# A change to a kernel

A Trainium2 kernel in Tile for eight cores. Each change is traced through the code before it is run; then its result is given, and at the end why.

## The inputs

From the reference program:

~~~python
D_MODEL = 1024
BATCH = 1
SEQ = 1024
DEPTH = 1
RET_HEADS = 8
RET_DK = 64
RET_DV = 128
RET_CHUNK = 128
ROPE_BASE = 10000.0
SB_HEADS = 8
SB_DH = 64
SB_BLOCK = 128
PEER_HEADS = 8
N_KEYS = 128
N_EXPERTS = N_KEYS * N_KEYS
PEER_TOPK = 16
PEER_DKEY = 256
PEER_CHUNK = 128
EPS = 1e-6
RET_QK = RET_HEADS * RET_DK
RET_V = RET_HEADS * RET_DV
SB_W = SB_HEADS * SB_DH
IN_SIZES = (RET_QK, RET_QK, RET_V, RET_V, SB_W, SB_W, SB_W, D_MODEL, D_MODEL)
IN_WIDTH = sum(IN_SIZES)
kernel_name = 'hybrid_retention_stickbreak_peer'
_drawn_inputs = setup_float32
def setup_float32(seed: int = 0) -> dict:
    key = jax.random.key(0)
    ks = jax.random.split(key, 17)
    f = jnp.float32
    nrm = lambda k, shape, s: jax.random.normal(k, shape, f) * s
    gain = lambda k, shape: 1.0 + 0.02 * jax.random.normal(k, shape, f)
    return {
        'x': jax.random.normal(ks[0], (BATCH, SEQ, D_MODEL), f),
        'norm_attn': gain(ks[1], (DEPTH, D_MODEL)),
        'w_in': nrm(ks[2], (DEPTH, D_MODEL, IN_WIDTH), D_MODEL ** -0.5),
        'ret_q_norm': gain(ks[3], (DEPTH, RET_DK)),
        'ret_k_norm': gain(ks[4], (DEPTH, RET_DK)),
        'ret_group_norm': gain(ks[5], (DEPTH, RET_V)),
        'sb_q_norm': gain(ks[6], (DEPTH, SB_DH)),
        'sb_k_norm': gain(ks[7], (DEPTH, SB_DH)),
        'w_branch_ret': nrm(ks[8], (DEPTH, RET_V, D_MODEL), RET_V ** -0.5),
        'w_branch_sb': nrm(ks[9], (DEPTH, SB_W, D_MODEL), SB_W ** -0.5),
        'w_out': nrm(ks[10], (DEPTH, D_MODEL, D_MODEL), D_MODEL ** -0.5),
        'norm_ffn': gain(ks[11], (DEPTH, D_MODEL)),
        'peer_w_q': nrm(ks[12], (DEPTH, D_MODEL, PEER_HEADS * PEER_DKEY), D_MODEL ** -0.5),
        'peer_sub_keys_1': nrm(ks[13], (DEPTH, N_KEYS, PEER_DKEY // 2), (PEER_DKEY // 2) ** -0.5),
        'peer_sub_keys_2': nrm(ks[14], (DEPTH, N_KEYS, PEER_DKEY // 2), (PEER_DKEY // 2) ** -0.5),
        'peer_u': nrm(ks[15], (DEPTH, N_EXPERTS, D_MODEL), D_MODEL ** -0.5),
        'peer_v': nrm(ks[16], (DEPTH, N_EXPERTS, D_MODEL), PEER_HEADS ** -0.5),
    }
def setup_float32(seed=0):
    import zlib
    import numpy as np
    out = dict(_drawn_inputs(seed))
    spreads = {}
    factors = {'ret_q_norm': 3.516,
     'ret_k_norm': 11.625,
     'ret_group_norm': 10.359,
     'sb_q_norm': 22.538,
     'sb_k_norm': 25.818,
     'norm_ffn': 9.863}
    for name, (base, spread) in spreads.items():
        noise = np.random.default_rng([zlib.crc32(name.encode()), seed]).standard_normal(out[name].shape)
        drawn = base * np.exp(spread * noise) if base else spread * noise
        out[name] = __import__('jax').numpy.asarray(drawn.astype(out[name].dtype))
    for name, factor in factors.items():
        out[name] = (out[name] * factor).astype(out[name].dtype)
    return out
def setup_inputs():
    return {k: jnp.asarray(v).astype(jnp.bfloat16) for k, v in setup_float32(0).items()}
~~~

## The kernel

This version passes the check below.

~~~python
import numpy as np
from concourse import mybir
import concourse.bass as bass
from concourse.kernels.custom_comms.mesh import tile_mesh_allgather_device, tile_mesh_alltoall_device
F32, F16, BF, I32 = mybir.dt.float32, mybir.dt.float16, mybir.dt.bfloat16, mybir.dt.int32
AF = mybir.ActivationFunctionType
OP = mybir.AluOpType
AX = mybir.AxisListType
GROUPS = [list(range(8))]
EPS = 1e-6
NEG = -3.0e38
COUNTS = [16 // (a + 1) for a in range(16)]
OFFS = np.cumsum([0] + COUNTS).tolist()
NCAND = OFFS[16]
QK_SECTIONS = ((0, 64, 0), (3072, 64, 64), (512, 64, 128), (3584, 64, 192))
V_SECTIONS = ((1024, 128, 256), (4096, 64, 384))
GATE_SECTIONS = ((2048, 128, 0), (4608, 128, 128), (5632, 128, 256))
def input_shard_spec():
    experts = (None, ("core_a", "core_b", "hbm"), None)
    return {"peer_u": experts, "peer_v": experts}
def tables():
    n = np.arange(128)
    half = np.arange(32, dtype=np.float32)
    freqs = (10000.0 ** (-half / 32)).astype(np.float32)
    ang = np.arange(1024, dtype=np.float32)[:, None] * freqs[None, :]
    cos, sin = np.cos(ang.astype(np.float64)), np.sin(ang.astype(np.float64))
    rope = np.concatenate([cos, cos, -sin, sin], axis=1).reshape(8, 128, 128).transpose(1, 0, 2).reshape(128, 1024)
    ident = np.eye(128)
    slot = np.broadcast_to(np.repeat(np.arange(16), 16), (128, 256))
    c16 = np.concatenate([rope, slot], axis=1).astype(np.float16)
    later = -(n[:, None] > n[None, :]).astype(np.float32)
    cbf = np.concatenate([ident, later, -np.ones((128, 128)), n[:, None] < n[None, :]], axis=1).astype(np.float32)
    code = np.concatenate([[a * 16 + b for b in range(COUNTS[a])] for a in range(16)])
    ci = np.concatenate([np.broadcast_to(n, (128, 128)), np.broadcast_to(code, (128, NCAND))], axis=1).astype(np.int32)
    heads = np.zeros((8, 128, 258), np.float64)
    for h in range(8):
        lg = np.log1p(-np.exp2(-5.0 - h))
        diff = n[None, :] - n[:, None]
        heads[h, :, 0:128] = np.where(diff >= 0, np.exp(lg * np.maximum(diff, 0)), 0.0)
        heads[h, :, 128:256] = np.exp(lg * (n + 1.0))[None, :]
        heads[h, :, 256] = np.exp(lg * (127.0 - n))
        heads[h, :, 257] = np.exp(lg * 128)
    iota8 = np.broadcast_to(n[:, None], (128, 128, 8)).reshape(128, 1024).astype(np.float16)
    return ident.astype(np.float16), c16, cbf, ci, heads.astype(np.float32), iota8
def kernel(tc, ins, outs):
    nc = tc.nc
    id_np, c16_np, cbf_np, ci_np, heads_np, iota8_np = tables()
    import ml_dtypes
    id_d = nc.inline_tensor(id_np, name="tab_ident")
    c16_d = nc.inline_tensor(c16_np, name="tab_half")
    cbf_d = nc.inline_tensor(cbf_np.astype(ml_dtypes.bfloat16), name="tab_bf")
    ci_d = nc.inline_tensor(ci_np, name="tab_int")
    heads_d = nc.inline_tensor(heads_np, name="tab_heads")
    iota8_d = nc.inline_tensor(iota8_np, name="tab_iota")
    pid = nc.sync.partition_id()
    V, S, T, G = nc.vector, nc.scalar, nc.tensor, nc.gpsimd
    def act(out, in_, func=AF.Copy, **kw):
        return S.activation(out, in_, func, **kw)
    def behind(later_inst, first_inst):
        info = mybir.DependencyInfo(mybir.DependencyClass.NoSync, mybir.DependencyReason.DATA)
        tc.add_manual_dep(later_inst.ins, first_inst.ins.name, info, reason="activation table order")
    P = tc.alloc_tile_pool(name="keep", bufs=1)
    PS1 = tc.alloc_tile_pool(name="ps1", bufs=1, space=bass.MemoryType.PSUM, reuse_waits="tile")
    UP = tc.alloc_tile_pool(name="experts", bufs=1)
    S1 = tc.alloc_tile_pool(name="first", bufs=1, reuse_waits="tile")
    def bank(tag, bufs, dtype=F32, shape=None):
        return PS1.tile(shape or [128, 512], dtype, name="p" + tag, tag=tag, bufs=bufs)
    ident = P.tile([128, 128], F16, name="ident")
    xown = P.tile([128, 1024], BF, name="xown")
    ga = P.tile([128, 8], BF, name="ga")
    gf = P.tile([128, 8], BF, name="gf")
    epsc = P.tile([128, 1], F32, name="epsc")
    V.memset(epsc[:], EPS)
    wt = S1.tile([128, 8, 448], BF, name="wt", tag="wt")
    wg = S1.tile([128, 8, 384], BF, name="wg")
    xall = P.tile([128, 8, 1024], F16, name="wbs", tag="wbs")
    c16 = P.tile([128, 1280], F16, name="c16")
    rope = c16[:, 0:1024].rearrange("p (i c) -> p i c", i=8)
    slot = c16[:, 1024:1280]
    def load_w(wt, sections):
        out = []
        for off, n, dst in sections:
            src = ins["w_in"][0, :, bass.ds(pid * n + off, n)].rearrange("(k p) c -> p k c", p=128)
            out.append(nc.sync.dma_start(out=wt[:, :, dst:dst + n], in_=src))
        return out
    nc.sync.dma_start(out=xown[:], in_=ins["x"][0, bass.ds(pid * 128, 128), :])
    nc.sync.dma_start(out=ident[:], in_=id_d[:])
    nc.sync.dma_start(out=ga[:], in_=ins["norm_attn"][0].rearrange("(k p) -> p k", p=128))
    load_w(wt, QK_SECTIONS)
    nc.sync.dma_start(out=c16[:], in_=c16_d[:])
    gains = S1.tile([128, 2, 64], BF, name="gains")
    for j, name in enumerate(("ret_q_norm", "ret_k_norm")):
        nc.sync.dma_start(out=gains[:, j:j + 1, :], in_=ins[name][0:1, :].partition_broadcast(128))
    load_w(wt, V_SECTIONS)
    S.preload_act_table_set("natural_log_exp_and_others")
    xs = S1.tile([128, 1024], F16, name="xs", tag="xs", bufs=2)
    xo = S1.tile([128, 1024], F16, name="xo", tag="xs", bufs=2)
    ss = S1.tile([128, 4], F32, name="ss")
    V.scalar_tensor_tensor(out=xs[:, 0:512], in0=xown[:, 0:512], scalar=1.0, in1=xown[:, 0:512], op0=OP.mult, op1=OP.mult,
                           accum_out=ss[:, 0:1])
    act(xs[:, 512:1024], xown[:, 512:1024], AF.Square, accum_out=ss[:, 1:2])
    V.tensor_tensor(out=ss[:, 2:3], in0=ss[:, 0:1], in1=ss[:, 1:2], op=OP.add)
    act(ss[:, 3:4], ss[:, 2:3], AF.Ln, scale=1.0 / 1024, bias=epsc[:])
    act(ss[:, 3:4], ss[:, 3:4], AF.Exp, scale=-0.5)
    pts = [bank("M", 2, F16, [128, 4, 128]) for _ in range(2)]
    for n in range(2):
        sl = slice(512 * n, 512 * n + 512)
        V.tensor_scalar(out=xs[:, sl], in0=xown[:, sl], scalar1=ss[:, 3:4], scalar2=None, op0=OP.mult)
    for n in range(2):
        for k in range(4):
            o = 512 * n + 128 * k
            T.transpose(pts[n][:, k], xs[:, o:o + 128], ident[:])
        V.tensor_tensor(out=xo[:, 512 * n:512 * n + 512].rearrange("p (k t) -> p k t", k=4), in0=pts[n][:],
                        in1=ga[:, 4 * n:4 * n + 4].unsqueeze(2).to_broadcast([128, 4, 128]), op=OP.mult)
    tile_mesh_allgather_device(tc, xall[:], xo[:], "R P F -> S P R F", replica_groups=GROUPS)
    held = []
    hd = S1.tile([128, 258], F32, name="hd")
    held.append(nc.sync.dma_start(out=hd[:], in_=heads_d[bass.ds(pid, 1)].rearrange("o p c -> (o p) c")))
    gq2 = S1.tile([128, 2], BF, name="gq2")
    V.memset(gq2[:], 1.0)
    for j, name in enumerate(("sb_q_norm", "sb_k_norm")):
        held.append(nc.sync.dma_start(out=gq2[64:128, j:j + 1], in_=ins[name][0].rearrange("(p o) -> p o", o=1)))
    cbf = P.tile([128, 512], BF, name="cbf")
    held.append(nc.sync.dma_start(out=cbf[:], in_=cbf_d[:]))
    identb, later, nones, smask = (cbf[:, 128 * j:128 * j + 128] for j in range(4))
    held += load_w(wg, GATE_SECTIONS)
    ggn = S1.tile([128, 1, 128], BF, name="ggn")
    held.append(nc.sync.dma_start(out=ggn[:], in_=ins["ret_group_norm"][0:1, bass.ds(pid * 128, 128)].partition_broadcast(128)))
    ci = P.tile([128, 128 + NCAND], I32, name="ci")
    held.append(nc.sync.dma_start(out=ci[:], in_=ci_d[:]))
    keys = P.tile([128, 2, 128], BF, name="keys")
    held.append(nc.sync.dma_start(out=keys[:, 0], in_=ins["peer_sub_keys_1"][0]))
    held.append(nc.sync.dma_start(out=keys[:, 1], in_=ins["peer_sub_keys_2"][0]))
    held.append(nc.sync.dma_start(out=gf[:], in_=ins["norm_ffn"][0].rearrange("(k p) -> p k", p=128)))
    def after(inst, first):
        info = mybir.DependencyInfo(mybir.DependencyClass.Sync, mybir.DependencyReason.DATA)
        tc.add_manual_dep(inst.ins, first.ins.name, info, reason="keep the DMA queue short")
    ra = S1.tile([128, 8, 2, 64], F16, name="ra")
    rb = S1.tile([128, 8, 2, 64], F16, name="rb")
    V.tensor_scalar(out=gains[:, 1], in0=gains[:, 1], scalar1=0.125, scalar2=None, op0=OP.mult)
    G.tensor_tensor(out=ra[:], in0=rope[:, :, 0:64].unsqueeze(2).to_broadcast([128, 8, 2, 64]),
                    in1=gains[:].unsqueeze(1).to_broadcast([128, 8, 2, 64]), op=OP.mult)
    for h in range(2):
        G.tensor_tensor(out=rb[:, :, :, 32 * h:32 * h + 32],
                        in0=rope[:, :, 64 + 32 * h:96 + 32 * h].unsqueeze(2).to_broadcast([128, 8, 2, 32]),
                        in1=gains[:, :, 32 - 32 * h:64 - 32 * h].unsqueeze(1).to_broadcast([128, 8, 2, 32]), op=OP.mult)
    gcol = S1.tile([128, 1], F32, name="gcol")
    V.memset(gcol[:], 1.0)
    V.tensor_scalar(out=gcol[64:128], in0=gq2[64:128, 0:1], scalar1=0.125, scalar2=None, op0=OP.mult)
    V.tensor_tensor(out=gcol[:], in0=gcol[:], in1=gq2[:, 1:2], op=OP.mult)
    ggh = S1.tile([128, 1, 128], F16, name="ggh")
    V.tensor_scalar(out=ggh[:], in0=ggn[:], scalar1=0.5, scalar2=None, op0=OP.mult)
    def rsqrt_steps(out, in_, scale, n):
        a = S1.tile([128, n], F32, name="rq_a", tag="rq_a")
        t = S1.tile([128, n], F32, name="rq_t", tag="rq_t")
        steps = [
            lambda: V.tensor_scalar(out=a[:], in0=in_, scalar1=scale, scalar2=EPS, op0=OP.mult, op1=OP.add),
            lambda: V.tensor_scalar(out=t[:].bitcast(I32), in0=a[:].bitcast(I32), scalar1=1, scalar2=None,
                                    op0=OP.logical_shift_right),
            lambda: V.tensor_scalar(out=out.bitcast(I32), in0=t[:].bitcast(I32), scalar1=-1, scalar2=0x5F3759DF, op0=OP.mult,
                                    op1=OP.add),
        ]
        for _ in range(3):
            steps += [
                lambda: V.tensor_tensor(out=t[:], in0=out, in1=out, op=OP.mult),
                lambda: V.scalar_tensor_tensor(out=t[:], in0=t[:], scalar=-0.5, in1=a[:], op0=OP.mult, op1=OP.mult),
                lambda: V.scalar_tensor_tensor(out=out, in0=t[:], scalar=1.5, in1=out, op0=OP.add, op1=OP.mult),
            ]
        return steps
    def rsqrt(out, in_, scale, n):
        for step in rsqrt_steps(out, in_, scale, n):
            step()
    mms = []
    def proj(out, i, lo, hi, w=None):
        w = wt if w is None else w
        for k in range(8):
            mms.append(T.matmul(out, xall[:, i, k * 128:(k + 1) * 128], w[:, k, lo:hi], start=k == 0, stop=k == 7))
    qT = S1.tile([128, 1024], F16, name="qT")
    kT = S1.tile([128, 1024], F16, name="kT")
    qdT = S1.tile([64, 1024], F16, name="qdT")
    kd = S1.tile([128, 8, 64], F16, name="kd")
    for b in range(2):
        t0 = 4 * b
        qk = S1.tile([128, 4, 256], F16, name="qk", tag="xs", bufs=2)
        s16 = S1.tile([128, 16], F32, name="s16")
        r16 = S1.tile([128, 16], F32, name="r16")
        for h in range(2):
            sq = S1.tile([128, 2, 256], F32, name="sq", tag="junk", bufs=2)
            pp = bank("A", 2)
            for i in range(2):
                proj(pp[:, 256 * i:256 * i + 256], t0 + 2 * h + i, 0, 256)
            act(sq[:], pp[:].rearrange("p (i c) -> p i c", i=2), AF.Square)
            act(qk[:, 2 * h:2 * h + 2], pp[:].rearrange("p (i c) -> p i c", i=2))
            V.tensor_reduce(out=s16[:, 8 * h:8 * h + 8], in_=sq[:].rearrange("p i (g c) -> p (i g) c", g=4), axis=AX.X,
                            op=OP.add)
        rsqrt(r16[:], s16[:], 1.0 / 64, 16)
        qs = S1.tile([128, 4, 2, 2, 64], F16, name="qs", tag="qs", bufs=2)
        qf = qs[:].rearrange("p i a g c -> p (i a g) c")
        V.tensor_tensor(out=qf, in0=qk[:].rearrange("p i (g c) -> p (i g) c", g=4),
                        in1=r16[:].unsqueeze(2).to_broadcast([128, 16, 64]), op=OP.mult)
        qn = qs[:, :, :, 0]
        t1 = S1.tile([128, 4, 2, 64], F16, name="t1", tag="t1", bufs=3)
        t2 = S1.tile([128, 4, 2, 64], F16, name="t2", tag="t1", bufs=3)
        V.tensor_tensor(out=t1[:], in0=qn, in1=ra[:, t0:t0 + 4], op=OP.mult)
        for h in range(2):
            V.tensor_tensor(out=t2[:, :, :, 32 * h:32 * h + 32], in0=qn[:, :, :, 32 - 32 * h:64 - 32 * h],
                            in1=rb[:, t0:t0 + 4, :, 32 * h:32 * h + 32], op=OP.mult)
        V.tensor_tensor(out=qn, in0=t1[:], in1=t2[:], op=OP.add)
        G.tensor_scalar(out=kd[:, t0:t0 + 4], in0=qs[:, :, 1, 0], scalar1=hd[:, 256:257], scalar2=None, op0=OP.mult)
        pt = bank("M", 2, F16, [128, 2, 512])
        for a in range(2):
            for i in range(4):
                T.transpose(pt[:, a, i * 128:(i + 1) * 128], qs[:, i, a].rearrange("p g c -> p (g c)"), ident[:])
        tok = slice(512 * b, 512 * b + 512)
        V.tensor_scalar(out=qT[:, tok], in0=pt[:, 0], scalar1=gcol[:], scalar2=None, op0=OP.mult)
        act(kT[:, tok], pt[:, 1])
        G.tensor_tensor(out=qdT[:, tok].rearrange("p (i c) -> p i c", i=4), in0=qT[0:64, tok].rearrange("p (i c) -> p i c", i=4),
                        in1=hd[0:64, 128:256].unsqueeze(1).to_broadcast([64, 4, 128]), op=OP.mult)
    rqT, rkT, sqT, skT = qT[0:64], kT[0:64], qT[64:128], kT[64:128]
    v16 = S1.tile([128, 8, 256], F16, name="v16")
    for h in range(4):
        pp = bank("A", 2, F32, [128, 2, 192])
        for i in range(2):
            proj(pp[:, i], 2 * h + i, 256, 448)
        act(v16[:, 2 * h:2 * h + 2, 0:192], pp[:])
        V.tensor_copy(v16[:, 2 * h:2 * h + 2, 192:256], pp[:, :, 128:192])
    gT = S1.tile([128, 8, 256], F16, name="gT")
    th = S1.tile([128, 8, 128], F16, name="th", tag="xs", bufs=2)
    silu = S1.tile([128, 8, 128], F16, name="silu", tag="xs", bufs=2)
    for d in held:
        after(d, mms[0])
    pieces = [(b, 0, 128 * b, 512) for b in (3, 2, 1, 0)]
    pieces += [(b, 1, max(512, 128 * b), 1024) for b in (7, 6, 5, 4, 3, 2, 1, 0)]
    sp32 = S1.tile([128, 4608], F32, name="sp32", tag="wt")
    spb = S1.tile([128, 4608], BF, name="spb")
    at = {}
    o = 0
    for b, hf, lo, hi in pieces:
        at[b, hf] = o - lo
        o += hi - lo
    beyond = {}
    acts = {}
    def scores(b, hf, lo, hi):
        o, w = at[b, hf] + lo, hi - lo
        pz = bank("Z", 3)
        T.matmul(pz[:, 0:w], skT[:, b * 128:(b + 1) * 128], sqT[:, lo:hi], start=True, stop=True)
        acts["sp"] = act(sp32[:, o:o + w], pz[:, 0:w], AF.Softplus)
        d = 0
        if lo == 128 * b:
            V.tensor_tensor(out=spb[:, o:o + 128], in0=sp32[:, o:o + 128], in1=smask, op=OP.mult)
            d = 128
        if w > d:
            G.tensor_copy(spb[:, o + d:o + w], sp32[:, o + d:o + w])
    def sums(b, hf):
        n0, n1 = max(512 * hf, 128 * (b + 1)), 512 * hf + 512
        nxt = spb[:, at[b + 1, hf] + n0:at[b + 1, hf] + n1]
        if (b + 1, hf) in beyond:
            p0, pv = beyond[b + 1, hf]
            ct = S1.tile([128, 512], BF, name="ct", tag="t1", bufs=3)
            cv = ct[:, 0:n1 - n0]
            V.tensor_tensor(out=cv[:, p0 - n0:], in0=nxt[:, p0 - n0:], in1=pv, op=OP.add)
            if p0 > n0:
                V.tensor_copy(cv[:, 0:p0 - n0], nxt[:, 0:p0 - n0])
            nxt = cv
        beyond[b, hf] = (n0, nxt)
    def weights(b, hf, lo, hi):
        o, w = at[b, hf] + lo, hi - lo
        if 128 * (b + 1) < hi:
            sums(b, hf)
        pe = bank("Z", 3)
        T.matmul(pe[:, 0:w], skT[:, b * 128:b * 128 + 128], sqT[:, lo:hi], start=True, stop=False)
        cs = beyond.get((b, hf))
        T.matmul(pe[:, 0:w], later, spb[:, o:o + w], start=False, stop=cs is None)
        if cs is not None:
            l2, src = cs
            T.matmul(pe[:, l2 - lo:w], nones, src, start=False, stop=True)
        V.tensor_tensor(out=pe[:, 0:w], in0=pe[:, 0:w], in1=sp32[:, o:o + w], op=OP.subtract)
        wsb = sp32[:, o:o + w].bitcast(F16)[:, 0:w]
        acts["exp"] = act(wsb, pe[:, 0:w], AF.Exp)
        if lo == 128 * b:
            G.tensor_tensor(out=wsb[:, 0:128], in0=wsb[:, 0:128], in1=smask, op=OP.mult)
    def values(po, hf, blocks, first, last):
        for bb in blocks:
            l2, o2 = max(512 * hf, 128 * bb), at[bb, hf]
            T.matmul(po[:, l2 - 512 * hf:512], v16[:, bb, 128:256],
                     sp32[:, o2 + l2:o2 + 512 * hf + 512].bitcast(F16)[:, 0:512 * hf + 512 - l2], start=bb == first,
                     stop=bb == last)
    sbT = S1.tile([128, 8, 128], F16, name="sbT")
    sc = S1.tile([128, 8, 128], F16, name="sc", tag="junk", bufs=2)
    st = S1.tile([128, 8, 128], F16, name="st", tag="junk", bufs=2)
    mv = S1.tile([128, 8, 2], F32, name="mv")
    rg = S1.tile([128, 8], F32, name="rg")
    var = S1.tile([128, 8], F32, name="var")
    ret = S1.tile([128, 8, 128], F16, name="ret", tag="ret")
    py = []
    def ret_scores(b):
        ps = bank("M", 2, F32, [128, 4, 128])
        for i in range(4):
            c = 4 * b + i
            T.matmul(ps[:, i], rkT[:, c * 128:(c + 1) * 128], rqT[:, c * 128:(c + 1) * 128], start=True, stop=True)
        V.tensor_tensor(out=sc[:, 4 * b:4 * b + 4], in0=ps[:], in1=hd[:, 0:128].unsqueeze(1).to_broadcast([128, 4, 128]),
                        op=OP.mult)
    def ret_states(b):
        pk = bank("M", 2, F32, [64, 4, 128])
        cs = range(4 * b, min(4 * b + 4, 7))
        for c in cs:
            T.matmul(pk[:, c % 4], kd[:, c], v16[:, c, 0:128], start=True, stop=True)
        def state(c):
            if c == 0:
                V.tensor_copy(st[0:64, 1], pk[:, 0])
            else:
                V.scalar_tensor_tensor(out=st[0:64, c + 1], in0=st[0:64, c], scalar=hd[0:64, 257:258], in1=pk[:, c % 4],
                                       op0=OP.mult, op1=OP.add)
        return [lambda c=c: state(c) for c in cs]
    def ret_values(b):
        p = bank("M", 2, F32, [128, 4, 128])
        py.append(p)
        for i in range(4):
            c = 4 * b + i
            T.matmul(p[:, i], sc[:, c], v16[:, c, 0:128], start=True, stop=c == 0)
            if c:
                T.matmul(p[:, i], qdT[:, c * 128:(c + 1) * 128], st[0:64, c], start=False, stop=True)
    def ret_stats(b):
        bs = [S1.tile([128, 6], F32, name="bs", bufs=4) for _ in range(4)]
        for i in range(4):
            V.bn_stats(out=bs[i][:], in_=py[b][:, i])
        for i in range(4):
            V.bn_aggr(out=mv[:, 4 * b + i], in_=bs[i][:])
    fill = []
    def gate_fill(b, g):
        box = []
        def some(k0):
            if not k0:
                box.append(bank("A", 2))
            pp = box[0]
            for k in (k0, k0 + 1):
                T.matmul(pp[:], wg[:, k, 128 + 128 * g:256 + 128 * g], xall[:, 4 * b:4 * b + 4, k * 128:(k + 1) * 128],
                         start=k == 0, stop=k == 7)
            if k0 == 6:
                act(gT[:, 4 * b:4 * b + 4, 128 * g:128 * g + 128], pp[:].rearrange("p (i t) -> p i t", i=4), AF.Tanh, scale=0.5)
        fill.extend(lambda k0=k0: some(k0) for k0 in range(0, 8, 2))
    def more(n=1):
        for _ in range(n):
            if fill:
                fill.pop(0)()
    def silu_part(b, pp):
        pv = pp[:].rearrange("p (i c) -> p i c", i=4)
        act(th[:, 4 * b:4 * b + 4], pv, AF.Tanh, scale=0.5)
        V.scalar_tensor_tensor(out=silu[:, 4 * b:4 * b + 4], in0=th[:, 4 * b:4 * b + 4], scalar=1.0, in1=pv, op0=OP.add,
                               op1=OP.mult)
    ENG = mybir.EngineType
    with tc.manual_schedule(engines={ENG.PE, ENG.DVE, ENG.Activation}):
        states = []
        pr = []
        for p in range(12):
            scores(*pieces[p])
            if p in (1, 3):
                ret_scores(p // 2)
            if p in (5, 7):
                states += ret_states(p // 7)
            if p >= 6 and states:
                states.pop(0)()
            if p >= 4:
                if p in (4, 8):
                    pr.append(bank("A", 2))
                proj(pr[-1][:, 128 * (p % 4):128 * (p % 4) + 128], p - 4, 0, 128, wg)
        for b in range(2):
            for g in range(2):
                gate_fill(b, g)
        po = bank("O", 1)
        for p in range(4):
            weights(*pieces[p])
            if states:
                states.pop(0)()
            if p < 2:
                silu_part(p, pr[p])
            if p == 2:
                G.tensor_tensor(out=silu[:], in0=silu[:], in1=ggh[:].to_broadcast([128, 8, 128]), op=OP.mult)
            if p > 1:
                more()
        weights(*pieces[4])
        more()
        ret_values(0)
        weights(*pieces[5])
        more()
        values(po, 0, (0, 3, 2, 1), 0, 1)
        ret_values(1)
        weights(*pieces[6])
        V.tensor_copy(sbT[:, 0:4].rearrange("p i c -> p (i c)"), po[:])
        more()
        ret_stats(0)
        weights(*pieces[7])
        more()
        ret_stats(1)
        V.tensor_copy(var[:], mv[:, :, 1])
        steps = rsqrt_steps(rg[:], var[:], 1.0, 8)
        for p in range(8, 12):
            weights(*pieces[p])
            for _ in range(3):
                steps.pop(0)()
            if p == 8:
                po = bank("O", 1)
            if p == 9:
                values(po, 1, (3, 7, 6, 5, 4), 3, 0)
            if p > 9:
                values(po, 1, (12 - p,), 3, 0)
            more(2)
        G.tensor_tensor(out=silu[:], in0=silu[:], in1=rg[:].unsqueeze(2).to_broadcast([128, 8, 128]), op=OP.mult)
        values(po, 1, (0,), 3, 0)
        act(sbT[:, 4:8].rearrange("p i c -> p (i c)"), po[:])
        more(16)
        for c in range(8):
            V.scalar_tensor_tensor(out=ret[:, c], in0=py[c // 4][:, c % 4], scalar=mv[:, c, 0:1], in1=silu[:, c],
                                   op0=OP.subtract, op1=OP.mult)
        pt = bank("M", 2, F16, [128, 8, 128])
        for c in range(8):
            T.transpose(pt[:, c], ret[:, c], ident[:])
        retT = S1.tile([128, 8, 128], F16, name="retT", tag="retT")
        V.tensor_copy(retT[:], pt[:])
        pre = S.preload_act_table_set("natural_log_exp_and_others")
    sbR = P.tile([128, 8, 128], F16, name="sbR", tag="sbR")
    tile_mesh_alltoall_device(tc, sbR[:], sbT[:], replica_groups=GROUPS)
    gsel = P.tile([128, 8, 256], F16, name="gsel", tag="gsel")
    tile_mesh_alltoall_device(tc, gsel[:], gT[:], replica_groups=GROUPS)
    retR = P.tile([128, 8, 128], F16, name="retR", tag="retR")
    tile_mesh_alltoall_device(tc, retR[:], retT[:], replica_groups=GROUPS)
    wb = P.tile([128, 16384], BF, name="wb", tag="wb")
    wbr = wb[:, 0:8192].rearrange("p (h d) -> p h d", h=8)
    wout = wb[:, 8192:16384].rearrange("p (h d) -> p h d", h=8)
    wbs = P.tile([128, 4, 1024], BF, name="wbs", tag="wbs")
    wq = P.tile([128, 8, 2048], BF, name="big", tag="big")
    loads = held[-2:]
    def load(out, in_):
        d = nc.sync.dma_start(out=out, in_=in_)
        if len(loads) >= 2:
            tc.add_manual_dep(d.ins, loads[-2].ins.name,
                              mybir.DependencyInfo(mybir.DependencyClass.Sync, mybir.DependencyReason.DATA), reason="short queue")
        loads.append(d)
    br_src = ins["w_branch_ret"][0].rearrange("(h p) d -> p h d", p=128)
    bs_src = ins["w_branch_sb"][0].rearrange("(h p) d -> p h d", p=128)
    out_src = ins["w_out"][0].rearrange("(h p) d -> p h d", p=128)
    wq_src = ins["peer_w_q"][0].rearrange("(k p) c -> p k c", p=128)
    for h in range(0, 8, 2):
        load(wbr[:, h:h + 2], br_src[:, h:h + 2])
    for h in range(0, 8, 2):
        load(wout[:, h:h + 2], out_src[:, h:h + 2])
    for k in range(8):
        load(wq[:, k], wq_src[:, k])
    xoT = P.tile([128, 8, 128], BF, name="xoT")
    pt = bank("M", 2, BF, [128, 8, 128])
    for k in range(8):
        T.transpose(pt[:, k], xown[:, k * 128:(k + 1) * 128], identb)
    act(xoT[:], pt[:])
    kyT = P.tile([128, 2, 128], BF, name="kyT")
    pt = bank("M", 2, BF, [128, 2, 128])
    for j in range(2):
        T.transpose(pt[:, j], keys[:, j], identb)
    V.tensor_copy(kyT[:], pt[:])
    uT = [UP.tile([128, 8, 128], BF, name=f"uv{e}", tag=f"uv{e}") for e in range(16)]
    for e in range(16):
        load(uT[e][:].rearrange("p k t -> p (k t)"), ins["peer_u"][0][e * 128:(e + 1) * 128, :])
    for h in range(0, 4, 2):
        load(wbs[:, h:h + 2], bs_src[:, h:h + 2])
    S1.release()
    S2 = tc.alloc_tile_pool(name="second", bufs=1, reuse_waits="tile")
    def bank2(tag, bufs, dtype=F32, shape=None):
        tag, bufs = {"M": ("A", 2), "H": ("Z", 3), "G": ("M", 2)}[tag]
        return bank(tag, bufs, dtype, shape)
    H = S2.tile([128, 4, 16, 256], F16, name="H")
    iota8 = S2.tile([128, 128, 8], F16, name="iota8")
    nc.sync.dma_start(out=iota8[:], in_=iota8_d[:].rearrange("p (i t) -> p i t", t=8))
    sbP = S2.tile([128, 4, 128], F16, name="sbP")
    sbr = sbR[:].rearrange("p (q two) t -> p q two t", two=2)
    V.tensor_copy(sbP[0:64], sbr[0:64, :, 0])
    act(sbP[64:128], sbr[64:128, :, 1])
    mab = S2.tile([128, 2, 8, 128], F32, name="mab", tag="sc_s")
    mA, mB = mab[:, 0], mab[:, 1]
    mix = S2.tile([128, 8, 128], F16, name="mix", tag="a1", bufs=2)
    for src, wgt, nh, m, g in ((retR, wbr, 8, mA, 0), (sbP, wbs, 4, mB, 1)):
        for n in range(2):
            pm = bank2("M", 2, F32, [128, 4, 128])
            for j in range(4):
                o = 128 * (4 * n + j)
                for h in range(nh):
                    T.matmul(pm[:, j], wgt[:, h, o:o + 128], src[:, h], start=h == 0, stop=h == nh - 1)
            V.scalar_tensor_tensor(out=m[:, 4 * n:4 * n + 4], in0=gsel[:, 4 * n:4 * n + 4, 128 * g:128 * g + 128], scalar=1.0,
                                   in1=pm[:], op0=OP.add, op1=OP.mult)
            if g:
                V.tensor_tensor(out=mix[:, 4 * n:4 * n + 4], in0=mA[:, 4 * n:4 * n + 4], in1=mB[:, 4 * n:4 * n + 4], op=OP.add)
    x2T = S2.tile([128, 8, 128], F16, name="x2T")
    x2g = S2.tile([128, 8, 128], F16, name="x2g", tag="a2", bufs=2)
    sq2 = S2.tile([128, 8, 128], BF, name="sq2", tag="a2", bufs=2)
    for n in range(2):
        px = bank2("M", 2, F32, [128, 4, 128])
        for j in range(4):
            o = 128 * (4 * n + j)
            for k in range(8):
                last_px = T.matmul(px[:, j], wout[:, k, o:o + 128], mix[:, k], start=k == 0, stop=k == 7)
        sl = slice(4 * n, 4 * n + 4)
        V.scalar_tensor_tensor(out=x2T[:, sl], in0=px[:], scalar=0.5, in1=xoT[:, sl], op0=OP.mult, op1=OP.add)
        act(sq2[:, sl], x2T[:, sl], AF.Square)
        V.tensor_tensor(out=x2g[:, sl], in0=x2T[:, sl], in1=gf[:, sl].unsqueeze(2).to_broadcast([128, 4, 128]), op=OP.mult)
    pn = bank2("M", 2, F32, [128, 128])
    for k in range(8):
        T.matmul(pn[:], nones, sq2[:, k], start=k == 0, stop=k == 7)
    rx = S2.tile([128, 1, 128], F32, name="rx")
    act(rx[:, 0], pn[:], AF.Ln, scale=-1.0 / 1024, bias=epsc[:])
    act(rx[:], rx[:], AF.Exp, scale=-0.5)
    hnT = S2.tile([128, 8, 128], F16, name="hnT")
    V.tensor_tensor(out=hnT[:], in0=x2g[:], in1=rx[:].to_broadcast([128, 8, 128]), op=OP.mult)
    hall = P.tile([128, 8, 1024], F16, name="wbs", tag="wbs")
    tile_mesh_allgather_device(tc, hall[:], hnT[:].rearrange("p k t -> p (k t)"), "R P F -> S P R F", replica_groups=GROUPS)
    xr = P.tile([128, 8, 128], F16, name="xr", tag="retR")
    tile_mesh_alltoall_device(tc, xr[:], x2T[:], replica_groups=GROUPS)
    xc = P.tile([128, 4, 8, 32], F16, name="xc", tag="sbR")
    G.tensor_copy(xc[:], xr[:].rearrange("p s (c t) -> p c s t", c=4))
    hv = hall[:].rearrange("p s (k c t) -> p k c s t", k=8, c=4)
    qT = S2.tile([128, 16, 128], F16, name="qT", tag="qT")
    sc_s = S2.tile([128, 16, 128], F32, name="sc_s", tag="sc_s")
    for q in range(4):
        pq = bank2("M", 2, F32, [128, 4, 128])
        for j in range(4):
            hs = 4 * q + j
            for k in range(8):
                T.matmul(pq[:, j], wq[:, k, hs * 128:(hs + 1) * 128], hnT[:, k], start=k == 0, stop=k == 7)
        act(qT[:, 4 * q:4 * q + 4], pq[:])
        pq = bank2("M", 2, F32, [128, 4, 128])
        for j in range(4):
            hs = 4 * q + j
            T.matmul(pq[:, j], qT[:, hs], kyT[:, hs % 2], start=True, stop=True)
        V.scalar_tensor_tensor(out=sc_s[:, 4 * q:4 * q + 4].bitcast(I32), in0=pq[:].bitcast(I32), scalar=-128,
                               in1=ci[:, 0:128].unsqueeze(1).to_broadcast([128, 4, 128]), op0=OP.bitwise_and,
                               op1=OP.bitwise_or)
    for e in range(16):
        pt = bank(*(("M", 2), ("O", 1))[e % 2], BF, [128, 8, 128])
        for k in range(8):
            behind(T.transpose(pt[:, k], uT[e][:, k], identb), last_px)
        cp = act if e % 2 else V.tensor_copy
        cp(uT[e][:], pt[:])
    top = S2.tile([128, 16, 16], F32, name="top")
    for hs in range(16):
        tmp = S2.tile([128, 128], F32, name="tmp", bufs=2)
        V.max(out=top[:, hs, 0:8], in_=sc_s[:, hs])
        V.match_replace(out=tmp[:], in_to_replace=top[:, hs, 0:8], in_values=sc_s[:, hs], imm_value=NEG)
        V.max(out=top[:, hs, 8:16], in_=tmp[:])
    tv = top[:].rearrange("p (h s) a -> p h s a", s=2)
    cand = S2.tile([128, 8, NCAND], F32, name="cand")
    for a in range(8):
        n = COUNTS[a]
        V.tensor_tensor(out=cand[:, :, OFFS[a]:OFFS[a] + n], in0=tv[:, :, 1, 0:n],
                        in1=tv[:, :, 0, a:a + 1].to_broadcast([128, 8, n]), op=OP.add)
    V.tensor_tensor(out=cand[:, :, OFFS[8]:NCAND], in0=tv[:, :, 0, 8:16], in1=tv[:, :, 1, 0:1].to_broadcast([128, 8, 8]),
                    op=OP.add)
    V.scalar_tensor_tensor(out=cand[:].bitcast(I32), in0=cand[:].bitcast(I32), scalar=-256,
                           in1=ci[:, 128:128 + NCAND].unsqueeze(1).to_broadcast([128, 8, NCAND]), op0=OP.bitwise_and,
                           op1=OP.bitwise_or)
    ts = S2.tile([128, 8, 16], F32, name="ts")
    for h in range(8):
        tmp = S2.tile([128, NCAND], F32, name="tmp2", bufs=2)
        V.max(out=ts[:, h, 0:8], in_=cand[:, h])
        V.match_replace(out=tmp[:], in_to_replace=ts[:, h, 0:8], in_values=cand[:, h], imm_value=NEG)
        V.max(out=ts[:, h, 8:16], in_=tmp[:])
    ge = S2.tile([128, 8, 16], F32, name="ge")
    V.tensor_tensor(out=ge[:], in0=ts[:], in1=ts[:, :, 0:1].to_broadcast([128, 8, 16]), op=OP.subtract)
    act(ge[:], ge[:], AF.Exp)
    gs = S2.tile([128, 8], F32, name="gs")
    V.tensor_reduce(out=gs[:], in_=ge[:], axis=AX.X, op=OP.add)
    V.reciprocal(out=gs[:], in_=gs[:])
    pick = S2.tile([128, 3, 128], F16, name="pick")
    V.tensor_tensor(out=pick[:, 2].rearrange("p (h k) -> p h k", h=8), in0=ge[:],
                    in1=gs[:].unsqueeze(2).to_broadcast([128, 8, 16]), op=OP.mult)
    ii = S2.tile([128, 16, 16], I32, name="ii")
    i16 = S2.tile([128, 16, 16], F16, name="i16")
    V.tensor_scalar(out=ii[:], in0=top[:].bitcast(I32), scalar1=127, scalar2=None, op0=OP.bitwise_and)
    V.tensor_copy(i16[:], ii[:])
    ivx = S2.tile([128, 16, 16, 16], F16, name="ivx", tag="sc_s")
    for q in range(4):
        act(ivx[:, 4 * q:4 * q + 4].rearrange("p h a k -> p (h a) k"),
            i16[:, 4 * q:4 * q + 4].rearrange("p h a -> p (h a)").unsqueeze(2).to_broadcast([128, 64, 16]))
    cc = S2.tile([128, 2, 128], I32, name="cc")
    c1 = S2.tile([128, 2, 128], F16, name="c1")
    tsi = ts[:].rearrange("p h k -> p (h k)").bitcast(I32)
    V.tensor_scalar(out=cc[:, 0], in0=tsi, scalar1=240, scalar2=4, op0=OP.bitwise_and, op1=OP.logical_shift_right)
    V.tensor_scalar(out=cc[:, 1], in0=tsi, scalar1=15, scalar2=None, op0=OP.bitwise_and)
    V.tensor_copy(c1[:], cc[:])
    iv = ivx[:].rearrange("p (h s) a k -> p h s (a k)", s=2)
    for s in range(2):
        eq = P.tile([128, 8, 256], F16, name="eq", tag="gsel")
        eqv = eq[:].rearrange("p h (a k) -> p h a k", a=16)
        cv = c1[:, s].rearrange("p (h k) -> p h k", h=8)
        V.tensor_tensor(out=eqv, in0=cv.unsqueeze(2).to_broadcast([128, 8, 16, 16]),
                        in1=slot.rearrange("p (a k) -> p a k", a=16).unsqueeze(1).to_broadcast([128, 8, 16, 16]), op=OP.is_equal)
        V.tensor_tensor(out=eq[:], in0=eq[:], in1=iv[:, :, s], op=OP.mult)
        for n in (128, 64, 32):
            V.tensor_tensor(out=eq[:, :, 0:n], in0=eq[:, :, 0:n], in1=eq[:, :, n:2 * n], op=OP.add)
        V.tensor_tensor(out=pick[:, s].rearrange("p (h k) -> p h k", h=8), in0=eq[:, :, 0:16], in1=eq[:, :, 16:32], op=OP.add)
    pt = bank2("M", 2, F16, [128, 3, 128])
    for j in range(3):
        T.transpose(pt[:, j], pick[:, j], ident[:])
    pickT = S2.tile([128, 3, 128], F16, name="pickT")
    V.tensor_copy(pickT[:], pt[:])
    Gr = P.tile([128, 4, 8, 512], F16, name="big", tag="big")
    Gs = P.tile([128, 4, 4096], F16, name="wb", tag="wb")
    vt = []
    def dense_h(e):
        for cp in range(2):
            ph = bank("O", 1) if (2 * e + cp) % 4 == 3 else bank("Z", 3)
            for k in range(8):
                T.matmul(ph[:], uT[e][:, k], hv[:, k, 2 * cp:2 * cp + 2], start=k == 0, stop=k == 7)
            act(H[:, 2 * cp:2 * cp + 2, e], ph[:].rearrange("p (c x) -> p c x", c=2), AF.Gelu_apprx_tanh)
        v = UP.tile([128, 1024], BF, name=f"uv{e}", tag=f"uv{e}")
        nc.sync.dma_start(out=v[:], in_=ins["peer_v"][0, e * 128:(e + 1) * 128, :])
        vt.append(v)
    def scatter(c):
        for q in range(4):
            t = 32 * c + 8 * q
            a1 = S2.tile([128, 128, 8], F16, name="a1", tag="a1", bufs=2)
            a2 = S2.tile([128, 128, 8], F16, name="a2", tag="a2", bufs=2)
            p1, p2, pw = (pickT[:, j:j + 1, t:t + 8].to_broadcast([128, 128, 8]) for j in range(3))
            V.tensor_tensor(out=a1[:], in0=iota8[:], in1=p1, op=OP.is_equal)
            V.tensor_tensor(out=a2[:], in0=iota8[:], in1=p2, op=OP.is_equal)
            (V if q == 3 else G).tensor_tensor(out=a1[:], in0=a1[:], in1=pw, op=OP.mult)
            for z in range(2):
                pg = bank2("G", 2)
                for j in range(4):
                    T.matmul(pg[:, 128 * j:128 * j + 128], a2[:, :, 4 * z + j], a1[:, :, 4 * z + j], start=True, stop=True)
                t2 = 8 * q + 4 * z
                dst = Gs[:, c].rearrange("p (i t) -> p t i", t=32)[:, t2:t2 + 4]
                if z:
                    act(dst, pg[:].rearrange("p (t i) -> p t i", t=4))
                else:
                    V.tensor_copy(dst, pg[:].rearrange("p (t i) -> p t i", t=4))
        tile_mesh_alltoall_device(tc, Gr[:, c], Gs[:, c].rearrange("p (r x) -> p r x", r=8), replica_groups=GROUPS)
    def gate(c):
        for hf in range(2):
            hsl = H[:, c].rearrange("p i (s t) -> p s i t", s=8)[:, 4 * hf:4 * hf + 4]
            V.tensor_tensor(out=hsl, in0=hsl, in1=Gr[:, c, 4 * hf:4 * hf + 4].rearrange("p s (i t) -> p s i t", i=16),
                            op=OP.mult)
    out_v = outs[0][0].rearrange("(s c t) d -> c s t d", s=8, c=4)
    def finish(j, yp):
        c, hf = divmod(j, 2)
        yr = S2.tile([128, 9, 128], F16, name="yr", bufs=2)
        pt = bank2("M", 2, F16, [128, 128])
        T.transpose(pt[:], xc[:, c, 4 * hf:4 * hf + 4].rearrange("p s t -> p (s t)"), ident[:])
        V.tensor_copy(yr[:, 8], pt[:])
        tile_mesh_alltoall_device(tc, yr[:, 0:8], yp[:].rearrange("p (r d) -> p r d", r=8), replica_groups=GROUPS)
        yo = S2.tile([128, 128], BF, name="yo", bufs=2)
        with nc.allow_low_precision("final sum is rounded once to the output type"):
            V.tensor_reduce(out=yo[:], in_=yr[:].rearrange("p s d -> p d s"), axis=AX.X, op=OP.add)
        fin = S2.tile([128, 8, 128], BF, name="fin", tag="a2", bufs=2)
        tile_mesh_allgather_device(tc, fin[:], yo[:], "R P F -> S P R F", replica_groups=GROUPS)
        for s in range(4):
            nc.sync.dma_start(out=out_v[c, 4 * hf + s], in_=fin[32 * s:32 * s + 32].rearrange("p r d -> p (r d)"))
    def dense_v(j):
        c, hf = divmod(j, 2)
        yp = S2.tile([128, 1024], F16, name="yp", tag="a1", bufs=2)
        for n in range(2):
            sl = slice(512 * n, 512 * n + 512)
            py = bank2("H", 4)
            for i in range(16):
                T.matmul(py[:], H[:, c, i, 128 * hf:128 * hf + 128], vt[i][:, sl], start=i == 0, stop=i == 15)
            if n:
                act(yp[:, sl], py[:])
            else:
                V.tensor_copy(yp[:, sl], py[:])
        return yp
    for c in range(4):
        scatter(c)
    for e in range(16):
        dense_h(e)
    for c in range(4):
        gate(c)
        for hf in range(2):
            finish(2 * c + hf, dense_v(2 * c + hf))
    S2.release()
    UP.release()
    PS1.release()
    P.release()
~~~

## The check

Each version is built for the chip and then run in the instruction-level simulator with its race detector on. The run must end, and the outputs must be finite and agree with the reference within bounds. A version can fail by a data race, a semaphore race, a deadlock, NaN or inf, wrong values, a read of memory that it has not written, or a refusal by the build. The simulator fills memory that was never written with NaN and refuses most reads of bytes that still belong to an earlier tile. Tile gives a tile its slot at its first write; tiles of one tag take their slots in the order in which the code first writes them, while other ready work may be reordered; a deadlock over slots is found when the kernel is built. The race detector takes semaphore waits and drains, with what follows from them, as order. Queue order serves between TensorE's matmuls and transposes, except in the row-tile case below; on another engine it does not order a compute instruction's write after an earlier compute instruction's read, whatever the distance. It also counts as data races, when nothing orders them, two engines on one PSUM bank and 32-partition quadrant, reads included; two matmuls from different row tiles of one tiling mode into one bank and quadrant; and two Pool instructions in which different Q7 cores both read or both write the same 16 partitions, the cores being counted from each operand's start partition. A wait on an engine's compute instruction covers its earlier compute instructions. Most reads of SBUF or PSUM bytes last written under another tensor's name are refused, padding included.

## Change 1, to the kernel above

~~~diff
--- before.py
+++ after.py
@@ -73,7 +73,7 @@
     V.memset(epsc[:], EPS)
     wt = S1.tile([128, 8, 448], BF, name="wt", tag="wt")
     wg = S1.tile([128, 8, 384], BF, name="wg")
-    xall = P.tile([128, 8, 1024], F16, name="wbs", tag="wbs")
+    xall = UP.tile([128, 8, 1024], F16, name="xall", tag="ux")
     c16 = P.tile([128, 1280], F16, name="c16")
     rope = c16[:, 0:1024].rearrange("p (i c) -> p i c", i=8)
     slot = c16[:, 1024:1280]
@@ -91,7 +91,6 @@
     gains = S1.tile([128, 2, 64], BF, name="gains")
     for j, name in enumerate(("ret_q_norm", "ret_k_norm")):
         nc.sync.dma_start(out=gains[:, j:j + 1, :], in_=ins[name][0:1, :].partition_broadcast(128))
-    load_w(wt, V_SECTIONS)
     S.preload_act_table_set("natural_log_exp_and_others")
     xs = S1.tile([128, 1024], F16, name="xs", tag="xs", bufs=2)
     xo = S1.tile([128, 1024], F16, name="xo", tag="xs", bufs=2)
@@ -113,7 +112,10 @@
         V.tensor_tensor(out=xo[:, 512 * n:512 * n + 512].rearrange("p (k t) -> p k t", k=4), in0=pts[n][:],
                         in1=ga[:, 4 * n:4 * n + 4].unsqueeze(2).to_broadcast([128, 4, 128]), op=OP.mult)
     tile_mesh_allgather_device(tc, xall[:], xo[:], "R P F -> S P R F", replica_groups=GROUPS)
-    held = []
+    warm = bank("O", 1)
+    for _ in range(14):
+        T.matmul(warm[:], ident[:], c16[:, 0:512], start=True, stop=True)
+    held = load_w(wt, V_SECTIONS)
     hd = S1.tile([128, 258], F32, name="hd")
     held.append(nc.sync.dma_start(out=hd[:], in_=heads_d[bass.ds(pid, 1)].rearrange("o p c -> (o p) c")))
     gq2 = S1.tile([128, 2], BF, name="gq2")
@@ -225,6 +227,7 @@
         act(v16[:, 2 * h:2 * h + 2, 0:192], pp[:])
         V.tensor_copy(v16[:, 2 * h:2 * h + 2, 192:256], pp[:, :, 128:192])
     gT = S1.tile([128, 8, 256], F16, name="gT")
+    rgate = S1.tile([128, 8, 128], F16, name="rgate")
     th = S1.tile([128, 8, 128], F16, name="th", tag="xs", bufs=2)
     silu = S1.tile([128, 8, 128], F16, name="silu", tag="xs", bufs=2)
     for d in held:
@@ -327,7 +330,7 @@
         for i in range(4):
             V.bn_aggr(out=mv[:, 4 * b + i], in_=bs[i][:])
     fill = []
-    def gate_fill(b, g):
+    def gate_fill(b, g, raw):
         box = []
         def some(k0):
             if not k0:
@@ -337,60 +340,63 @@
                 T.matmul(pp[:], wg[:, k, 128 + 128 * g:256 + 128 * g], xall[:, 4 * b:4 * b + 4, k * 128:(k + 1) * 128],
                          start=k == 0, stop=k == 7)
             if k0 == 6:
-                act(gT[:, 4 * b:4 * b + 4, 128 * g:128 * g + 128], pp[:].rearrange("p (i t) -> p i t", i=4), AF.Tanh, scale=0.5)
+                dst, src = gT[:, 4 * b:4 * b + 4, 128 * g:128 * g + 128], pp[:].rearrange("p (i t) -> p i t", i=4)
+                if raw:
+                    V.tensor_copy(dst, src)
+                else:
+                    act(dst, src, AF.Tanh, scale=0.5)
         fill.extend(lambda k0=k0: some(k0) for k0 in range(0, 8, 2))
     def more(n=1):
         for _ in range(n):
             if fill:
                 fill.pop(0)()
-    def silu_part(b, pp):
-        pv = pp[:].rearrange("p (i c) -> p i c", i=4)
-        act(th[:, 4 * b:4 * b + 4], pv, AF.Tanh, scale=0.5)
-        V.scalar_tensor_tensor(out=silu[:, 4 * b:4 * b + 4], in0=th[:, 4 * b:4 * b + 4], scalar=1.0, in1=pv, op0=OP.add,
-                               op1=OP.mult)
+    def silu_mm(b):
+        pp = bank("A", 2)
+        for i in range(4):
+            proj(pp[:, 128 * i:128 * i + 128], 4 * b + i, 0, 128, wg)
+        V.tensor_copy(rgate[:, 4 * b:4 * b + 4], pp[:].rearrange("p (i c) -> p i c", i=4))
     ENG = mybir.EngineType
     with tc.manual_schedule(engines={ENG.PE, ENG.DVE, ENG.Activation}):
         states = []
-        pr = []
-        for p in range(12):
+        for g in range(2):
+            gate_fill(0, g, True)
+        for p in range(3):
             scores(*pieces[p])
-            if p in (1, 3):
-                ret_scores(p // 2)
-            if p in (5, 7):
-                states += ret_states(p // 7)
-            if p >= 6 and states:
+        silu_mm(0)
+        scores(*pieces[3])
+        ret_scores(0)
+        silu_mm(1)
+        for p in range(4, 12):
+            scores(*pieces[p])
+            if p == 5:
+                ret_scores(1)
+            if p in (6, 8):
+                states += ret_states(p // 8)
+            if p > 6 and states:
                 states.pop(0)()
-            if p >= 4:
-                if p in (4, 8):
-                    pr.append(bank("A", 2))
-                proj(pr[-1][:, 128 * (p % 4):128 * (p % 4) + 128], p - 4, 0, 128, wg)
-        for b in range(2):
-            for g in range(2):
-                gate_fill(b, g)
+            more()
+        for g in range(2):
+            gate_fill(1, g, False)
         po = bank("O", 1)
         for p in range(4):
             weights(*pieces[p])
             if states:
                 states.pop(0)()
-            if p < 2:
-                silu_part(p, pr[p])
-            if p == 2:
+            if p == 0:
+                act(th[:], rgate[:], AF.Tanh, scale=0.5)
+            if p == 1:
+                G.scalar_tensor_tensor(out=silu[:], in0=th[:], scalar=1.0, in1=rgate[:], op0=OP.add, op1=OP.mult)
                 G.tensor_tensor(out=silu[:], in0=silu[:], in1=ggh[:].to_broadcast([128, 8, 128]), op=OP.mult)
-            if p > 1:
-                more()
+                act(gT[:, 0:4], gT[:, 0:4], AF.Tanh, scale=0.5)
         weights(*pieces[4])
-        more()
         ret_values(0)
         weights(*pieces[5])
-        more()
         values(po, 0, (0, 3, 2, 1), 0, 1)
         ret_values(1)
         weights(*pieces[6])
         V.tensor_copy(sbT[:, 0:4].rearrange("p i c -> p (i c)"), po[:])
-        more()
         ret_stats(0)
         weights(*pieces[7])
-        more()
         ret_stats(1)
         V.tensor_copy(var[:], mv[:, :, 1])
         steps = rsqrt_steps(rg[:], var[:], 1.0, 8)
@@ -404,7 +410,6 @@
                 values(po, 1, (3, 7, 6, 5, 4), 3, 0)
             if p > 9:
                 values(po, 1, (12 - p,), 3, 0)
-            more(2)
         G.tensor_tensor(out=silu[:], in0=silu[:], in1=rg[:].unsqueeze(2).to_broadcast([128, 8, 128]), op=OP.mult)
         values(po, 1, (0,), 3, 0)
         act(sbT[:, 4:8].rearrange("p i c -> p (i c)"), po[:])
@@ -442,6 +447,8 @@
     wq_src = ins["peer_w_q"][0].rearrange("(k p) c -> p k c", p=128)
     for h in range(0, 8, 2):
         load(wbr[:, h:h + 2], br_src[:, h:h + 2])
+    for h in range(0, 4, 2):
+        load(wbs[:, h:h + 2], bs_src[:, h:h + 2])
     for h in range(0, 8, 2):
         load(wout[:, h:h + 2], out_src[:, h:h + 2])
     for k in range(8):
@@ -456,11 +463,11 @@
     for j in range(2):
         T.transpose(pt[:, j], keys[:, j], identb)
     V.tensor_copy(kyT[:], pt[:])
-    uT = [UP.tile([128, 8, 128], BF, name=f"uv{e}", tag=f"uv{e}") for e in range(16)]
+    uT = [UP.tile([128, 8, 128], BF, name=f"uv{e}", tag=f"uv{e}") for e in range(8)]
+    ux = UP.tile([128, 8, 8, 128], BF, name="ux", tag="ux")
+    uT += [ux[:, e] for e in range(8)]
     for e in range(16):
         load(uT[e][:].rearrange("p k t -> p (k t)"), ins["peer_u"][0][e * 128:(e + 1) * 128, :])
-    for h in range(0, 4, 2):
-        load(wbs[:, h:h + 2], bs_src[:, h:h + 2])
     S1.release()
     S2 = tc.alloc_tile_pool(name="second", bufs=1, reuse_waits="tile")
     def bank2(tag, bufs, dtype=F32, shape=None):
@@ -608,7 +615,7 @@
             for k in range(8):
                 T.matmul(ph[:], uT[e][:, k], hv[:, k, 2 * cp:2 * cp + 2], start=k == 0, stop=k == 7)
             act(H[:, 2 * cp:2 * cp + 2, e], ph[:].rearrange("p (c x) -> p c x", c=2), AF.Gelu_apprx_tanh)
-        v = UP.tile([128, 1024], BF, name=f"uv{e}", tag=f"uv{e}")
+        v = UP.tile([128, 1024], BF, name=f"uv{e}", tag=f"uv{e}") if e < 8 else ux[:, e - 8].rearrange("p k t -> p (k t)")
         nc.sync.dma_start(out=v[:], in_=ins["peer_v"][0, e * 128:(e + 1) * 128, :])
         vt.append(v)
     def scatter(c):
~~~

### Trace

1. The diff, hunk by hunk.
 - `xall` moves from pool `keep`, tag `wbs`, to `UP`, tag `ux`, with the same 16 KiB.
 - `load_w(wt, V_SECTIONS)` moves into `held`, and 14 `warm` matmuls go into PSUM tag `O`.
 - `rgate` (2048 B) is added to S1.
 - `gate_fill` gains `raw`; `silu_part` is replaced by `silu_mm`, which uses tag `A`.
 - The order inside the manual schedule changes: projections, `ret_scores`, `ret_states`, state pops and fills.
 - The silu product moves to GpSimd, and tanh of `gT[:, 0:4]` becomes in place.
 - The `wbs` load moves up.
 - Experts 8..15 become slices of one tile `ux`, and `v` for e >= 8 reuses those slices.

2. `xall` and tag `ux`. `xall` is 8*1024*2 = 16384 B, and `ux` is 8*8*128*2 = 16384 B. UP had 16*2048 = 32768 B and now has 8*2048 + 16384 = 32768 B. Tag `wbs` stays at 16384 B because of `hall`. First writes on `ux` are the allgather into `xall`, then the load of expert 8, in code order. The last readers of `xall` are the gate-fill matmuls run by `more(16)`. None of them needs an expert load, so the wait of load 8 is one-way.

3. Space in S1, in bytes.
 - P: small tiles 2400, wbs 16384, c16 2560, cbf 1024, ci 736, keys 512, sbR/gsel/retR 8192, wb and big 65536, xoT and kyT 2560. Sum 99904.
 - UP: 32768.
 - S1, first part: wt tag 18432 (sp32), wg 6144, gains 256, xs 4096, ss/hd/gq2/ggn 1376, ra and rb 4096, gcol/ggh/rq 416, qT/kT/qdT 6144, kd 1024, s16/r16 128. Sum 42112.
 - S1, second part: junk 4096, qs 4096, t1 3072, v16 4096, gT 4096, rgate 2048, spb 9216, sbT 2048, mv/rg/var 128, ret 2048, bs 128, retT 2048. Sum 37120.
 - Total: 99904 + 32768 + 79232 = 211904. The Trainium skill puts the usable part at about 208 KiB, 212992 B. That leaves about 1,000 B. S2 is unchanged and smaller, about 75.8 KB. It fits by these numbers, narrowly.

4. V sections held behind `mms[0]`. Is there a cycle? `mms[0]` is the k = 0 matmul and reads `wt[:, 0, 0:256]`, elements 0..255 of the row. The V loads write from column 256 of each k, so their lowest element is 256. The ranges are disjoint, even as bounding intervals. Later matmuls may wait on the V loads, but `mms[0]` comes before them. The gains, QK sections and c16 are still loaded unheld, and nothing `mms[0]` needs sits in `held`. Only dependencies kept per whole tile would make a cycle, and the printed lines do not show such tracking. `v16` projections read columns 256:448 after the loads by RAW.

5. `warm`. Operands are `ident` [128,128] F16 and `c16[:, 0:512]` F16, output 512 fp32 columns, one bank. Both operands have loads ahead. Nothing reads `warm`. The next tile of tag `O` is `po`, first written by a TensorE matmul with start=True. Both use all 128 rows, and the skill states that matmuls start and complete in program order, so no row-tile conflict arises.

6. Fills. `fill` gets 2*4 = 8 items for b = 0. The loop p = 4..11 calls `more()` 8 times: p = 4..7 run g = 0, p = 8..11 run g = 1, whose copy comes at p = 11. So `gT[:, 0:4]` columns 0:256 are fully written before the in-place Tanh at weights p = 1. The eight b = 1 items are appended afterwards and all run in `more(16)`. Those use Tanh directly on 4:8, so each half gets tanh exactly once, with scale 0.5.

7. Tag `A` has two bufs. The order is v16 tiles, `silu_mm(0)`, `silu_mm(1)`, fill g0, fill g1, then b = 1. Each is emptied by a DVE copy or ACT right after its last matmul, before the tile two later begins. No in-order engine waits on something placed behind it.

8. Tag `M` and states. Order: scores(0) after p = 3, scores(1) at p = 5, states(0) at p = 6, states(1) at p = 8. Scores are drained by the multiply into `sc` at once. State pops happen at p = 7, 8, 9, 10, 11 (c = 0..4) and weights p = 0, 1 (c = 5, 6): seven in all, matching 4 + 3. At p = 7 the list holds the four of batch 0; p = 8 appends before popping. `ret_values(0)` after `weights(*pieces[4])` takes the slot of states(0), drained at p = 10; `ret_values(1)` takes that of states(1), drained at weights p = 1. `st` is complete by then.

9. Silu. `rgate` halves are written by `silu_mm(0)` and `silu_mm(1)` before `act(th[:], rgate[:], ...)`. Then `(th + 1.0) * rgate` equals the old (tanh(x/2)+1)*x, now rounded to F16 first, a small error. `th` and `silu` on tag `xs` are still first written in that order, after both `qk`. The later GpSimd multiplies read and write `silu` from partition 0 with one core per 16 partitions, so no two cores share partitions.

10. Is `G.scalar_tensor_tensor` allowed on GpSimd? All operands are SBUF F16 and the scalar is an immediate, so the PSUM ban does not apply. The Trainium skill does not say whether this opcode exists there; it stays a residual build risk.

11. `wbs` loads moved up. The tag is now fresh at that point, and `hall` follows it in code order. The short-queue chain still points backwards.

12. `ux` slices. `uT[e]` is an AP [128,8,128], so `uT[e][:]` and `uT[e][:, k]` index correctly; `v` is [128,1024]. Is peer_v written while `uT[e]` is read? The v DMA hits the same tile and slice that `dense_h(e)` read, traced after those matmuls, so access history gives a WAR wait. Expert e+1 uses another slice. The name stays `ux` throughout, and every slice is loaded before its transposes.

13. Weighing. No line gives a race, a stale read or a cycle, and counts of fills and states match. The riskiest new access is the `ux` load over `xall`, closed by the shared tag and the release after the last gate fill. The narrow margin of about 1,000 B and the GpSimd opcode are remaining build risks. The forecast is a pass.

Verdict before the run: it passes the check (chance of passing: 76 in 100).

### Result

The version was refused by the build.

~~~text
ValueError: I-648: Engine Pool is invalid for TensorScalarPtr instruction. Must be DVE. A scalar_tensor_tensor runs only on the Vector engine (DVE), and the compiler refuses the program. Use nc.vector.scalar_tensor_tensor
~~~

## Trying a fix

Step 10 named this risk. I-648 calls the instruction TensorScalarPtr and rejects engine Pool; the changed silu line, `G.scalar_tensor_tensor`, is its only printed use through `G`. As a `scalar_tensor_tensor` the product has to run on DVE, its engine before the change; the following `G.tensor_tensor` may stay on GpSimd.

~~~diff
--- before.py
+++ after.py
@@ -386,5 +386,5 @@
                 act(th[:], rgate[:], AF.Tanh, scale=0.5)
             if p == 1:
-                G.scalar_tensor_tensor(out=silu[:], in0=th[:], scalar=1.0, in1=rgate[:], op0=OP.add, op1=OP.mult)
+                V.scalar_tensor_tensor(out=silu[:], in0=th[:], scalar=1.0, in1=rgate[:], op0=OP.add, op1=OP.mult)
                 G.tensor_tensor(out=silu[:], in0=silu[:], in1=ggh[:].to_broadcast([128, 8, 128]), op=OP.mult)
                 act(gT[:, 0:4], gT[:, 0:4], AF.Tanh, scale=0.5)
~~~

Every `scalar_tensor_tensor` now names DVE. In DVE's fixed order the product stands after the `rgate` copies, and `act(th[:], ...)` comes earlier in the Activation order, so no cycle arises. Operands and the space total stay the same. The refusal may have hidden a later one: the margin of about 1,000 B in SBUF, or the `ux` slices that take the place of tiles. Those counts look sound, so a pass is likely. Chance of passing: 82 in 100.

The patched version passed the check.

The run confirms the cure: with the product on `V` the program is accepted and passes the check, in the simulator and not on a chip. No order is added beyond the queue it joins. The patch gives up one part of the change, the silu product on GpSimd. Multiplying `th` by `rgate` and then adding `rgate`, both with `G.tensor_tensor`, an instruction used there already, should mend that line too and would keep it.

## Why change 1 failed

The deciding rule is the build's own: `scalar_tensor_tensor` exists on the Vector engine only, wherever its operands lie. That `th`, `rgate` and `silu` are all in SBUF therefore does not help. Before the change `silu_part` issued the same product as `V.scalar_tensor_tensor`, and that engine choice was its whole protection.

On a chip. The build refuses this version, so no program exists and nothing reaches a chip.

The trace in hindsight. Step 10 asked the right question and did not close it. It ruled out the PSUM ban and left "a residual build risk"; step 13 then forecast a pass at 76.

The printed code gave a strong hint. Every other `scalar_tensor_tensor` is on `V`, while `G` issues only `tensor_tensor`, `tensor_scalar` and `tensor_copy`. A new pairing of engine and instruction should have weighed more than the slot questions.

Step 3's figures add up to its 42112, 37120 and 211904. The patched version leaves the tiles as they were and passes, so neither the space nor the `ux` slices hid a second fault.

To carry over. When a change moves an instruction to another engine, as `scalar_tensor_tensor` went from `nc.vector` to `nc.gpsimd`, check that the engine has that instruction at all, besides checking the operands' memory; the build accepts `scalar_tensor_tensor` on DVE only.
